# A change to a kernel

A Trainium2 kernel in Tile. Each change is traced through the code before it is run; then its result is given, and at the end why.

## The inputs

From the reference program:

~~~python
D_MODEL = 1024
BATCH = 1
SEQ = 1024
DEPTH = 2
LRU_WIDTH = D_MODEL
LRU_BLOCKS = 8
LRU_BLOCK = LRU_WIDTH // LRU_BLOCKS
CONV_WIDTH = 4
LRU_C = 8.0
HEAD_DIM = 64
N_Q_HEADS = D_MODEL // HEAD_DIM
N_KV_HEADS = 2
GQA_GROUP = N_Q_HEADS // N_KV_HEADS
ATTN_WIDTH = N_Q_HEADS * HEAD_DIM
KV_WIDTH = N_KV_HEADS * HEAD_DIM
WINDOW = 128
REL_BUCKETS = 32
REL_MAX_DIST = 128
CHUNK = 128
GMLP_WIDTH = 2 * D_MODEL
GMLP_GROUPS = 8
GMLP_GROUP_DIM = GMLP_WIDTH // GMLP_GROUPS
EPS = 1e-6
N_EVEN = (DEPTH + 1) // 2
N_ODD = DEPTH // 2
IN_A_SPLITS = (LRU_WIDTH, LRU_WIDTH, ATTN_WIDTH, KV_WIDTH, KV_WIDTH, ATTN_WIDTH)
IN_A_WIDTH = sum(IN_A_SPLITS)
OUT_A_WIDTH = LRU_WIDTH + ATTN_WIDTH
IN_C_WIDTH = 3 * GMLP_WIDTH
kernel_name = "hybrid_rglru_swa_sink_chunked_gmlp"
~~~

The reference program's inputs, by name, type and shape:

~~~text
x: float32 [1, 1024, 1024]
norm_a: float32 [1, 1024]
w_in_a: float32 [1, 1024, 4352]
conv_w: float32 [1, 4, 1024]
conv_b: float32 [1, 1024]
gate_a_w: float32 [1, 8, 128, 128]
gate_a_b: float32 [1, 1024]
gate_x_w: float32 [1, 8, 128, 128]
gate_x_b: float32 [1, 1024]
lru_lambda: float32 [1, 1024]
q_norm_g: float32 [1, 64]
k_norm_g: float32 [1, 64]
sinks: float32 [1, 16]
w_out_a: float32 [1, 2048, 1024]
rel_bias: float32 [32, 16]
norm_c: float32 [1, 1024]
w_in_c: float32 [1, 1024, 6144]
ln_v_g: float32 [1, 2048]
ln_v_b: float32 [1, 2048]
spatial_w: float32 [1, 8, 128, 128]
spatial_b: float32 [1, 8, 128]
w_out_c: float32 [1, 2048, 1024]
~~~

## The kernel

This version passes the check below. Parts that the changes do not touch are left out, as marked.

~~~python
import math
from contextlib import ExitStack
import numpy as np
import concourse.bass as bass
import concourse.tile as tile
from concourse import mybir
from concourse.masks import make_identity
from concourse._compat import with_exitstack
F32 = mybir.dt.float32
F32R = mybir.dt.float32r
AF = mybir.ActivationFunctionType
ALU = mybir.AluOpType
AX = mybir.AxisListType
ET = mybir.EngineType
P = 128
S = 1024
D = 1024
NT = S // P
KT = D // P
HD = 64
NH = 16
NKV = 2
EPS = 1e-6
SPLIT_STEPS = {2: 7, 3: 8, 4: 9, 6: 10}
NEG = -1.0e30
C_ZA, C_GA, C_Q, C_K, C_V, C_GB = 0, 1024, 2048, 3072, 3200, 3328
W_IN_A = 4352
GW = 2048
NDIST = 383
R_CONV_W, R_CONV_B, R_GAB, R_GXB, R_LAM = 0, 32, 40, 48, 56
N_ROWS = 64
def bc(ap, pos, n):
    dims = [list(d) for d in ap.ap]
    dims.insert(pos, [0, n])
    return bass.AP(tensor=ap.tensor, offset=ap.offset, ap=dims)
def flip(ap):
    dims = [list(d) for d in ap.ap]
    step, n = dims[-1]
    dims[-1] = [-step, n]
    return bass.AP(tensor=ap.tensor, offset=ap.offset + step * (n - 1), ap=dims)
def rows_bc(ap, n):
    return bass.AP(tensor=ap.tensor, offset=ap.offset, ap=[[0, P], [1, n]])
# ... lines 43 to 47 left out
):
    nc = tc.nc
    ctx.enter_context(tc.manual_schedule(engines={ET.PE}))
    w_in_a, w_out_a, w_in_c, w_out_c = w_in_a[0], w_out_a[0], w_in_c[0], w_out_c[0]
    x, out = x[0], out[0]
    const = ctx.enter_context(tc.tile_pool(name="const", bufs=1))
    big = ctx.enter_context(tc.tile_pool(name="big", bufs=16))
    wpool = ctx.enter_context(tc.tile_pool(name="wpool", bufs=5))
    rawpool = ctx.enter_context(tc.tile_pool(name="rawpool", bufs=2))
    ps = ctx.enter_context(tc.tile_pool(name="ps", bufs=8, space=bass.MemoryType.PSUM))
    dram = ctx.enter_context(tc.tile_pool(name="dram", bufs=1, space=bass.MemoryType.DRAM))
    def bank(name):
        return ps.tile([P, 512], F32, tag="p", name=name)
    def big_tile(dt, name):
        return big.tile([P, 2048], dt, tag="m", name=name)
    specs = []
    index = {}
    def add_spec(key, src):
        index[key] = len(specs)
        specs.append(src)
    def cols_k4(w, kh, c0):
        return w[kh * 512:(kh + 1) * 512, c0:c0 + 256].rearrange("(k p) c -> p k c", p=P)
    def cols_k8(w, c0):
        return w[:, c0:c0 + P].rearrange("(k p) c -> p k c", p=P)
    def cols_k2(w, r0, c0):
        return w[r0:r0 + 256, c0:c0 + 512].rearrange("(k p) c -> p k c", p=P)
# ... lines 74 to 89 left out
    def fetch_weights(i):
        for j in range(len(raws), min(i, last_spec[0]) + 1):
            raws[j] = rawpool.tile([P, specs[j].shape[1], specs[j].shape[2]], F32, tag="raw", name=f"raw{j}")
            nc.sync.dma_start(out=raws[j], in_=specs[j])
    def load_weights(i, prefetch=True):
        for j in range(len(wtiles), min(i, last_spec[0]) + 1):
            fetch_weights(j)
            hi = wpool.tile(list(raws[j].shape), F32R, tag="wh", name=f"wh{j}")
            lo = wpool.tile(list(raws[j].shape), F32R, tag="wl", name=f"wl{j}")
            nc.scalar.copy(out=hi, in_=raws[j])
            nc.vector.tensor_tensor(out=lo, in0=raws[j], in1=hi.bitcast(F32), op=ALU.subtract)
            wtiles.append((hi, lo))
            if prefetch:
                fetch_weights(j + 2)
    def weight(*key):
        i = index[key]
        load_weights(i + ahead[0])
        return wtiles[i]
    def mm3(acc, lh, ll, rh, rl, first, last, shared=False):
        nc.tensor.matmul(acc, lhsT=lh, rhs=rh, start=first, stop=False, skip_group_check=shared)
        nc.tensor.matmul(acc, lhsT=lh, rhs=rl, start=False, stop=False, skip_group_check=shared)
        nc.tensor.matmul(acc, lhsT=ll, rhs=rh, start=False, stop=last, skip_group_check=shared)
    ident = const.tile([P, P], F32, name="ident")
    make_identity(nc, ident)
    half_neg = const.tile([P, 8], F32, name="half_neg")
    nc.vector.memset(half_neg, -0.5)
    pair_ones = const.tile([P, 2], F32, name="pair_ones")
# ... lines 117 to 119 left out
    def power_rsqrt(dst, mean, width, name):
        m = small.tile([P, width], F32, tag="rsq", name=name)
        nc.vector.tensor_scalar(out=m, in0=mean[0], scalar1=mean[1], scalar2=EPS, op0=ALU.mult, op1=ALU.add)
        nc.gpsimd.tensor_tensor(out=dst, in0=m, in1=half_neg[:, :width], op=ALU.pow)
    small = ctx.enter_context(tc.tile_pool(name="small", bufs=4))
    def norm_rs(xt, t, pool):
        xs = pool.tile([P, D], F32, tag="x4k", name=f"nxs{t}", bufs=3)
        ss = small.tile([P, 1], F32, tag="nss", name=f"nss{t}")
        nc.scalar.activation(out=xs, in_=xt, func=AF.Square, accum_out=ss)
        rs = small.tile([P, 1], F32, tag="nrs", name=f"nrs{t}")
        power_rsqrt(rs, (ss, 1.0 / D), 1, f"nm{t}")
        return xs, rs
    def norm_mul(xt, xs, rs, gain, parts=1):
        n = D // parts
        for i in range(parts):
            sl = slice(i * n, (i + 1) * n)
            nc.vector.scalar_tensor_tensor(out=xs[:, sl], in0=xt[:, sl], scalar=rs, in1=gain[:, sl],
                                           op0=ALU.mult, op1=ALU.mult)
    def h_tiles(tag):
        return [[[big_tile(F32R, f"{tag}{part}{i}{j}").rearrange("p (k s) -> p k s", k=4) for j in range(2)]
                 for i in range(2)] for part in "hl"]
    def h_at(hs, k, s0, n):
        return hs[k // 4][s0 // 512][:, k % 4, s0 % 512:s0 % 512 + n]
    def norm_transpose(xs, name, hh, hl, t):
        for i in range(2):
            pt = bank(f"pt{name}_{i}")
            for k in range(4):
                nc.tensor.transpose(pt[:, k * P:(k + 1) * P], xs[:, (4 * i + k) * P:(4 * i + k + 1) * P], ident)
            src = pt.rearrange("p (k s) -> p k s", k=4)
            c0 = (t % 4) * P
            dst_h = hh[i][t // 4][:, :, c0:c0 + P]
            dst_l = hl[i][t // 4][:, :, c0:c0 + P]
            nc.scalar.copy(out=dst_h, in_=src)
            nc.vector.tensor_tensor(out=dst_l, in0=src, in1=dst_h.bitcast(F32), op=ALU.subtract)
    def proj_stationary_w(acc, key, hh, hl, s0, k0=0, k1=8):
        wh, wl = weight(*key)
        for k in range(k0, k1):
            mm3(acc, wh[:, k, :], wl[:, k, :], h_at(hh, k, s0, 512), h_at(hl, k, s0, 512),
                k == 0, k == 7)
    hh, hl = h_tiles("h")
    cols = const.tile([P, N_ROWS], F32, name="cols")
    sink_bc = const.tile([P, NH], F32, name="sink_bc")
    gk2 = const.tile([P, HD], F32, name="gk2")
    c_full = const.tile([P, 8], F32, name="c_full")
    c_half = const.tile([P, 8], F32, name="c_half")
    rdram = dram.tile([NH, 384], F32, name="rdram")
    x1dram = dram.tile([S, D], F32, name="x1dram")
    vdram = dram.tile([8, P, NT, 256], F32, name="vdram")
    ydram = dram.tile([8, P, 2, S], F32, name="ydram")
    p0 = ExitStack()
    pre = p0.enter_context(tc.tile_pool(name="pre", bufs=1, reuse_waits="tile"))
    xps = {}
    def load_x(t):
        if t % 2 == 0:
            xps[t // 2] = big_tile(F32, f"xp{t // 2}").rearrange("p (t c) -> p t c", t=2)
        xt = xps[t // 2][:, t % 2, :]
        nc.sync.dma_start(out=xt, in_=x[t * P:(t + 1) * P, :])
        return xt
    manual = tc.manual_schedule(engines={ET.Activation, ET.DVE, ET.Pool, ET.SP})
    manual.__enter__()
    xts = [load_x(0), load_x(1)]
    gain_a = pre.tile([P, D], F32, name="gain_a")
# ... lines 182 to 184 left out
    gq_bc = pre.tile([P, HD], F32, name="gq_bc")
    gk_bc = pre.tile([P, HD], F32, name="gk_bc")
# ... lines 187 to 190 left out
    v_tiles = [big_tile(F32R, f"vt{i}")[:, :1536].rearrange("p (b h c) -> p b h c", b=4, h=NKV) for i in range(2)]
    def kv_pass(t, w_part, h_part, first, last):
        if first:
            kst[t] = bank(f"pk{t}")
        hs = (hh, hl)[h_part]
        for kh in range(2):
            w = weight("kv", kh)[w_part]
            for k in range(4):
                kk = kh * 4 + k
                nc.tensor.matmul(kst[t][:, :256], lhsT=h_at(hs, kk, t * P, P), rhs=w[:, k, :],
                                 start=first and kk == 0, stop=last and kk == 7)
    def kv_raw(t):
        kraw = pre.tile([P, 256], F32, tag="kraw", name=f"kraw{t}", bufs=2)
# ... lines 204 to 207 left out
        sq = pre.tile([P, P], F32, tag="ksq", name=f"ksq{t}", bufs=2)
        nc.vector.tensor_tensor(out=sq, in0=kraw[:, :P], in1=kraw[:, :P], op=ALU.mult)
        ss = small.tile([P, 2], F32, tag="kss", name=f"kss{t}")
        nc.vector.tensor_reduce(out=ss, in_=sq.rearrange("p (h d) -> p h d", d=HD), axis=AX.X, op=ALU.add)
        rs = small.tile([P, 2], F32, tag="krs", name=f"krs{t}")
# ... lines 213 to 215 left out
    def k_norm(t):
        kraw, rs = kst[t]
        kn = pre.tile([P, 2, HD], F32, tag="kn", name=f"kn{t}", bufs=2)
        for h in range(2):
            nc.vector.scalar_tensor_tensor(out=kn[:, h, :], in0=kraw[:, h * HD:(h + 1) * HD],
                                           scalar=rs[:, h:h + 1], in1=gk2, op0=ALU.mult, op1=ALU.mult)
        ks_h = pre.tile([P, 2, 2, HD], F32R, tag="ks_h", name=f"ks_h{t}", bufs=2)
        ks_l = pre.tile([P, 2, 2, HD], F32R, tag="ks_l", name=f"ks_l{t}", bufs=2)
        nc.scalar.copy(out=ks_h, in_=bc(kn, 2, 2))
        nc.gpsimd.tensor_tensor(out=ks_l, in0=bc(kn, 2, 2), in1=ks_h.bitcast(F32), op=ALU.subtract)
        kst[t] = ks_h, ks_l
    def k_transpose(t, ks_h, ks_l):
        pt = bank(f"pkt{t}")
        for h in range(2):
            for r, ks in enumerate((ks_h, ks_l)):
                nc.tensor.transpose(pt[:, (2 * h + r) * P:(2 * h + r + 1) * P],
                                    ks[:, h].bitcast(F32).rearrange("p r d -> p (r d)"), ident)
        for h in range(2):
            nc.scalar.copy(out=kt[h][:, :, t * P:(t + 1) * P],
                           in_=pt[:, h * 256:(h + 1) * 256].rearrange("p (r s) -> p r s", r=2))
    def col(r0, n):
        return cols[:, r0 + n:r0 + n + 1]
    rel_ext = pre.tile([33, NH], F32, name="rel_ext")
    oh = pre.tile([33, NDIST + 1], F32, name="oh")
    rows = pre.tile([N_ROWS, P], F32, name="rows")
    nc.vector.memset(rel_ext, NEG)
    def load_consts():
        nc.sync.dma_start(out=sink_bc, in_=rows_bc(sinks[0], NH))
        nc.sync.dma_start(out=rel_ext[0:32, :], in_=rel_bias)
        nc.sync.dma_start(out=oh, in_=onehot)
        for r0, src in ((R_CONV_B, conv_b), (R_GAB, gate_a_b), (R_GXB, gate_x_b), (R_LAM, lru_lambda)):
            nc.sync.dma_start(out=rows[r0:r0 + 8, :], in_=src[0].rearrange("(k p) -> k p", p=P))
        nc.sync.dma_start(out=rows[R_CONV_W:R_CONV_W + 32, :],
                          in_=conv_w[0].rearrange("w (k p) -> (w k) p", p=P))
    def tail_consts():
        pb = bank("pb")
        nc.tensor.matmul(pb[:NH, :NDIST + 1], lhsT=rel_ext, rhs=oh, start=True, stop=True)
        rsb = pre.tile([NH, NDIST + 1], F32, name="rsb")
        nc.vector.tensor_copy(out=rsb, in_=pb[:NH, :NDIST + 1])
        nc.sync.dma_start(out=rdram, in_=rsb)
        pr = bank("pr")
        nc.tensor.transpose(pr[:, :N_ROWS], rows, ident[:N_ROWS, :N_ROWS])
        nc.vector.tensor_copy(out=cols, in_=pr[:, :N_ROWS])
    gb_acc = {}
    yb = [None] * 4
    def gb_step(c, f, half, khalf):
        if yb[c] is None:
            yb[c] = big_tile(F32, f"yb{c}").rearrange("p (f s) -> p f s", f=2)
        if khalf == 0:
            gb_acc[0] = bank(f"gb{c}_{f}_{half}")
        acc = gb_acc[0]
        proj_stationary_w(acc, ("gb", 2 * c + f), hh, hl, half * 512, khalf * 4, khalf * 4 + 4)
        return (yb[c][:, f, half * 512:(half + 1) * 512], acc) if khalf == 1 else None
    def gb_silu(c):
        nc.scalar.activation(out=yb[c], in_=yb[c], func=AF.Silu)
    def gb_part(c, f, half):
        for kh in range(2):
            evac = gb_step(c, f, half, kh)
        nc.scalar.copy(out=evac[0], in_=evac[1])
    def decay_consts():
        lam = cols[:, R_LAM:R_LAM + 8]
        sp = [const.tile([P, 8], F32, name=f"sp{i}") for i in range(5)]
# ... lines 278 to 295 left out
    def norm_next(t):
        if t < NT:
            xsr[t] = norm_rs(xts[t], t, pre)
    def mul_next(t):
        if t < NT:
            norm_mul(xts[t], *xsr[t], gain_a, parts=2 if t < 2 else 1)
    def transpose_next(t):
        if t < NT:
            norm_transpose(xsr[t][0], t, hh, hl, t)
# ... lines 305 to 352 left out
    at = p1.enter_context(tc.tile_pool(name="at", bufs=2, reuse_waits="tile"))
# ... lines 354 to 356 left out
    def bias_tile(hp):
        if hp not in bias_tiles:
            bt = at.tile([P, 2, 256], F32, tag="bias", name=f"bias{hp}")
            src = bass.AP(tensor=rdram.tensor, offset=rdram.offset + hp * 2 * 384,
                          ap=[[1, P], [384, 2], [1, 256]])
            nc.sync.dma_start(out=bt, in_=src)
            bias_tiles[hp] = bt
        return bias_tiles[hp]
    q_state = {}
    def q_step(hc, j):
        c, half = divmod(hc, 2)
        p, kh = divmod(j, 2)
        if kh == 0:
            q_state["acc"] = bank(f"pq{hc}_{p}")
        proj_stationary_w(q_state["acc"], ("q", c, p), hh, hl, half * 512, kh * 4, kh * 4 + 4)
        return kh == 1
    def q_parts(hc, p):
        acc = q_state["acc"]
        if p == 0:
            q_state[hc] = at.tile([P, 4, 4, P], F32R, tag="qs", name=f"qs{hc}"), []
        qs = q_state[hc][0]
        def block(p0):
            return flip(acc[p0:p0 + HD, :].rearrange("p (b s) -> p b s", b=4))
        sq = at.tile([P, 4, P], F32, tag="sq", name=f"sq{hc}_{p}", bufs=1)
# ... lines 381 to 387 left out
    def q_stats(hc, p, sq):
        acc = bank(f"st{hc}_{p}")
        for b in range(4):
            nc.tensor.matmul(acc[:, 2 * b:2 * b + 2], lhsT=sq[:, b, :], rhs=pair_ones, start=True, stop=True)
        m = small.tile([P, 8], F32, tag="qm", name=f"qm{hc}_{p}", bufs=2)
        rs = small.tile([P, 8], F32, tag="qrs", name=f"qrs{hc}_{p}", bufs=5)
        rms = small.tile([P, 8], F32, tag="qrms", name=f"qrms{hc}_{p}", bufs=5)
        nc.vector.tensor_scalar(out=m, in0=acc[:, :8], scalar1=1.0 / HD, scalar2=EPS, op0=ALU.mult, op1=ALU.add)
        nc.gpsimd.tensor_tensor(out=rs, in0=m, in1=half_neg, op=ALU.pow)
        nc.gpsimd.tensor_tensor(out=rms, in0=m, in1=rs, op=ALU.mult)
        q_state[hc][1].append((rs, rms))
    def att_bias(u):
        c, b = units[u]
        k0 = 0 if b else P
        e = at.tile([P, 4, 256], F32, tag="e", name=f"e{u}")
# ... lines 403 to 412 left out
    def att_s(u):
# ... lines 414 to 419 left out
        qs, norms = q_state[2 * c + b // 4]
        mx = small.tile([P, 4], F32, tag="mx", name=f"mx{u}")
        nm = small.tile([P, 4], F32, tag="nm", name=f"nm{u}")
        sums = small.tile([P, 4], F32, tag="sums", name=f"sums{u}")
# ... lines 424 to 440 left out
        es = small.tile([P, 4], F32, tag="es", name=f"es{u}")
        nc.vector.tensor_tensor(out=es, in0=sink_bc[:, 4 * c:4 * c + 4], in1=nm, op=ALU.add)
        st["nm"], st["sums"], st["es"] = nm, sums, es
    def att_exp(u):
        st = state[u]
        e = st["e"][:, :, st["k0"]:256]
        for h in range(4):
            nc.scalar.activation(out=e[:, h], in_=e[:, h], func=AF.Exp,
                                 bias=st["nm"][:, h:h + 1], accum_out=st["sums"][:, h:h + 1])
        nc.scalar.activation(out=st["es"], in_=st["es"], func=AF.Exp)
    def att_scale(u):
        st = state[u]
        e = st["e"][:, :, st["k0"]:256]
        den = small.tile([P, 4], F32, tag="den", name=f"den{u}")
        nc.vector.tensor_tensor(out=den, in0=st["sums"], in1=st["es"], op=ALU.add)
        nc.vector.reciprocal(out=den, in_=den)
        for h in range(4):
            nc.vector.tensor_scalar(out=e[:, h], in0=e[:, h], scalar1=den[:, h:h + 1], scalar2=None, op0=ALU.mult)
    def att_pt(u):
# ... lines 460 to 462 left out
        for half in range(0 if b else 1, 2):
# ... lines 464 to 466 left out
            ph = at.tile([P, 2, 2, P], F32R, tag=f"ph{half}", name=f"ph{u}_{half}", bufs=1)
            pl = at.tile([P, 2, 2, P], F32R, tag=f"pl{half}", name=f"pl{u}_{half}", bufs=1)
# ... lines 469 to 472 left out
    def att_pv(u):
# ... lines 474 to 487 left out
        ot = at.tile([P, 256], F32, tag="ot", name=f"ot{u}")
# ... lines 489 to 491 left out
    def att_out(u):
        c, b = units[u]
        acc, ot = state[u]["acc"], state[u]["ot"]
        nc.vector.tensor_tensor(out=ot[0:HD, :], in0=acc[0:HD, 0:256], in1=ot[0:HD, :], op=ALU.add)
        nc.vector.tensor_tensor(out=ot[HD:P, :], in0=acc[HD:P, 256:512], in1=ot[HD:P, :], op=ALU.add)
        y = yb[c][:, :, b * P:(b + 1) * P]
        nc.gpsimd.tensor_tensor(out=y, in0=flip(ot.rearrange("p (j s) -> p j s", j=2)), in1=y, op=ALU.mult)
        state[u] = None
    za0 = [None]
    mix_acc = {}
    def mix_a_part(n, kind, half, khalf):
        if khalf == 0:
            mix_acc[n, kind, half] = bank(f"{kind}{n}_{half}")
        proj_stationary_w(mix_acc[n, kind, half], (kind, n), hh, hl, half * 512, khalf * 4, khalf * 4 + 4)
    def mix_a_product(n, kind):
        for half in range(2):
            for kh in range(2):
                mix_a_part(n, kind, half, kh)
    def mix_a_first(b):
        if b == 0:
            za0[0] = big_tile(F32, "za0").rearrange("p (i s) -> p i s", i=2)
        i, half, kh = b // 4, (b // 2) % 2, b % 2
        mix_a_part(0, ("za", "ga")[i], half, kh)
        return (za0[0][:, i, half * 512:(half + 1) * 512], mix_acc[0, ("za", "ga")[i], half]) if kh else None
    NU = len(units)
    manual = tc.manual_schedule(engines={ET.Activation, ET.DVE, ET.Pool})
# ... lines 518 to 526 left out
    for t in range(NU + 2):
# ... lines 528 to 541 left out
        if 1 <= t <= NU:
            att_exp(t - 1)
        if new and c and b == 0:
            gb_silu(c)
        if new:
# ... lines 547 to 550 left out
        if 1 <= t <= NU:
            att_scale(t - 1)
        if new and b in SPLIT_STEPS:
            load_weights(SPLIT_STEPS[b] + 4 * c)
        if q_done:
# ... lines 556 to 562 left out
        if t >= 2:
            att_out(t - 2)
    manual.__exit__(None, None, None)
    p1.close()
    def load_x1(src, tiles):
        for i in range(len(tiles), len(tiles) + 2):
            xt = big_tile(F32, "x1").rearrange("p (t c) -> p t c", t=2)
            nc.sync.dma_start(out=xt, in_=src[i * 256:(i + 1) * 256, :].rearrange("(t p) c -> p t c", p=P))
            tiles.append(xt)
    def split_a(hi, lo, src):
        hi, lo = [part.rearrange("p (k s) -> p k s", k=2) for part in (hi, lo)]
        nc.scalar.copy(out=hi, in_=src)
        nc.vector.tensor_tensor(out=lo, in0=src, in1=hi.bitcast(F32), op=ALU.subtract)
        return hi, lo
    def split_b(src, name):
        hi = wpool.tile([P, 2, 512], F32R, tag="wh", name=f"wh_{name}")
        lo = wpool.tile([P, 2, 512], F32R, tag="wl", name=f"wl_{name}")
        nc.scalar.copy(out=hi, in_=src)
        nc.vector.tensor_tensor(out=lo, in0=src, in1=hi.bitcast(F32), op=ALU.subtract)
        return hi, lo
    def load_quarter(alloc, w, r0, nh):
        ts = []
        for j in range(2):
            ts.append(alloc(j))
            nc.sync.dma_start(out=ts[j], in_=cols_k2(w, r0 + 256 * j, nh * 512))
        return ts
    def raw_quarter(w, r0, nh, name):
        return load_quarter(lambda j: rawpool.tile([P, 2, 512], F32, tag="raw", name=f"{name}{j}"), w, r0, nh)
    def winograd(acc_tiles, pool_of, w, parts, b11, first_a, done, after):
        sub, add = ALU.subtract, ALU.add
        plan = [(0, False, (0, 0)), (1, False, (0, 0)), (1, False, (1, 1)), (0, True, (0, 1)), (1, True, (0, 1)),
                (0, True, (1, 1)), (0, True, (1, 0))]
        turns = [(i, n) for i in range(3) for n in range(2)] + [(i, n) for n in range(2) for i in (3, 4)] + \
            [(i, n) for i in (5, 6) for n in range(2)]
        needs = [[], ["b21"], ["b12"], ["b22"], [], ["b11"], ["b21"]]
        t = [b11[0], None]
        b = {}
        xs = {}
        loaded = [0]
        def load_b(s):
            while loaded[0] <= min(s, len(turns) - 1):
                i, n = turns[loaded[0]]
                for name in needs[i]:
                    kh, nh = int(name[1]) - 1, int(name[2]) - 1
                    b[n, name] = load_quarter(
                        lambda j: pool_of().tile([P, 2, 512], F32, tag="braw", name=f"{name}_{i}{n}_{j}", bufs=4),
                        w, parts[n][0] + kh * 512, nh)
                if (i, n) == (1, 0):
                    t[1] = load_quarter(lambda j: pool_of().tile([P, 2, 512], F32, tag="t1", name=f"b11_{j}", bufs=2),
                                        w, parts[1][0], 0)
                loaded[0] += 1
        def combine(eng, dst, p, q, op):
            for j in range(2):
                eng.tensor_tensor(out=dst[j], in0=p[j], in1=q[j], op=op)
        def quarter(n, kh, h):
            return [parts[n][1](2 * kh + j)[:, :, h * 512:(h + 1) * 512] for j in range(2)]
        def sums_a(n, i):
            a11, a21, a12, a22 = [quarter(n, kh, h) for kh in range(2) for h in range(2)]
            if i == 1:
                xs[n] = [pool_of().tile([P, 2, 512], F32, tag="x4k", name=f"sa{n}_{j}", bufs=3) for j in range(2)]
                combine(nc.vector, xs[n], a21, a22, add)
            elif i == 2:
                combine(nc.vector, a21, a11, a21, sub)
                combine(nc.vector, a11, xs[n], a11, sub)
            else:
                combine(nc.vector, a12, a12, a11, sub)
        early = {1: [(0, 1)], 2: [(0, 2)], 3: [(1, 1)], 4: [(1, 2)], 5: [(0, 4)], 7: [(1, 4)]}
        def sources(i, n):
            if i == 0:
                return quarter(n, 0, 0), b11[n]
            if i == 1:
                return quarter(n, 1, 0), b[n, "b21"]
            if i == 2:
                combine(nc.vector, t[n], b[n, "b12"], t[n], sub)
                return xs[n], t[n]
            if i == 3:
                combine(nc.vector, t[n], b[n, "b22"], t[n], sub)
                return quarter(n, 0, 0), t[n]
            if i == 4:
                return quarter(n, 1, 0), b[n, "b22"]
            if i == 5:
                combine(nc.vector, b[n, "b11"], t[n], b[n, "b11"], sub)
                return quarter(n, 0, 1), b[n, "b11"]
            combine(nc.vector, t[n], b[n, "b21"], t[n], sub)
            return quarter(n, 1, 1), t[n]
        def operands(s):
            load_b(s + 1)
            src_a, src_b = sources(*turns[s])
            pa, pb = [], []
            for j in range(2):
                if s == 0 and j == 0:
                    pa.append(first_a)
                else:
                    parts_tile = big_tile(F32R, f"wa{s}_{j}")
                    pa.append(split_a(parts_tile[:, :1024], parts_tile[:, 1024:], src_a[j]))
                pb.append(split_b(src_b[j], f"w{s}_{j}"))
            return pa, pb
        sets = {}
        manual = tc.manual_schedule(engines={ET.Pool, ET.SP})
        manual.__enter__()
        ops = operands(0)
        count = len(turns)
        for s, (i, n) in enumerate(turns):
            for args in early.get(s, []):
                sums_a(*args)
            nxt = operands(s + 1) if s + 1 < count else None
            pa, pb = ops
            bank_set, adds, (ih, nh) = plan[i]
            if not adds and n == 0:
                sets[bank_set] = [bank(f"m{s}_{m}") for m in range(4)]
            accs = sets[bank_set]
            order = [(j, m) for m in range(4) for j in range(2)] if s == count - 1 else \
                [(j, m) for j in range(2) for m in range(4)]
            for j, m in order:
                for k in range(2):
                    sl = slice(m * P, (m + 1) * P)
                    mm3(accs[m], pa[j][0][:, k, sl], pa[j][1][:, k, sl], pb[j][0][:, k, :], pb[j][1][:, k, :],
                        not adds and n == 0 and j == 0 and k == 0, n == 1 and j == 1 and k == 1, shared=True)
                if j == 1 and n == 1:
                    tok = 4 * ih + m
                    dst = acc_tiles[tok // 2][:, tok % 2, nh * 512:(nh + 1) * 512]
                    nc.vector.tensor_tensor(out=dst, in0=accs[m], in1=dst, op=add)
                    if i in (1, 4, 5, 6):
                        done(tok, nh, dst)
                after(s, j, m)
            ops = nxt
        manual.__exit__(None, None, None)
    ahead[0] = 4
    ya = [None] * 4
    p3 = ExitStack()
    ma = p3.enter_context(tc.tile_pool(name="ma", bufs=1, reuse_waits="tile"))
    def mix_a_conv(n):
        if n == 0:
            z = za0[0][:, 0, :]
        else:
            z = ma.tile([P, S], F32, tag="z", name=f"z{n}")
            for h in range(2):
                nc.scalar.copy(out=z[:, h * 512:(h + 1) * 512], in_=mix_acc[n, "za", h])
        xa = ma.tile([P, S], F32, tag="xa", name=f"xa{n}", bufs=2)
# ... lines 702 to 706 left out
    def mix_a_split(n, xa):
        xh = ma.tile([P, S], F32R, tag="xh", name=f"xh{n}")
        xl = ma.tile([P, S], F32R, tag="xl", name=f"xl{n}")
        nc.scalar.copy(out=xh, in_=xa)
        nc.vector.tensor_tensor(out=xl, in0=xa, in1=xh.bitcast(F32), op=ALU.subtract)
        return xa, xh, xl
    def mix_a_silu(n):
        sg = ma.tile([P, S], F32, tag="sg", name=f"sg{n}")
        if n % 2 == 0:
            ya[n // 2] = big_tile(F32, f"ya{n // 2}").rearrange("p (f s) -> p f s", f=2)
        y = ya[n // 2][:, n % 2, :]
        for h in range(2):
            sl = slice(h * 512, (h + 1) * 512)
            ga = mix_acc[n, "ga", h] if n else za0[0][:, 1, sl]
            nc.scalar.activation(out=sg[:, sl], in_=ga, func=AF.Sigmoid)
            nc.vector.tensor_tensor(out=y[:, sl], in0=ga, in1=sg[:, sl], op=ALU.mult)
        return y
    def mix_a_gates(n, xa, xh, xl):
        gr = ma.tile([P, 2, P], F32, tag="gr", name=f"gr{n}")
        nc.sync.dma_start(out=gr[:, 0, :], in_=gate_a_w[0, n])
        nc.sync.dma_start(out=gr[:, 1, :], in_=gate_x_w[0, n])
        gh = ma.tile([P, 2, P], F32R, tag="gh", name=f"gh{n}")
        gl = ma.tile([P, 2, P], F32R, tag="gl", name=f"gl{n}")
        nc.scalar.copy(out=gh, in_=gr)
        nc.vector.tensor_tensor(out=gl, in0=gr, in1=gh.bitcast(F32), op=ALU.subtract)
        r = ma.tile([P, S], F32, tag="r", name=f"r{n}", bufs=2)
        it = ma.tile([P, S], F32, tag="it", name=f"it{n}")
# ... lines 734 to 740 left out
    def mix_a_scan(n, r, it, xa):
        em = ma.tile([P, S], F32, tag="sg", name=f"em{n}")
        nc.scalar.activation(out=em, in_=r, func=AF.Tanh, scale=c_half[:, n:n + 1])
        nc.scalar.activation(out=r, in_=r, func=AF.Exp, scale=c_full[:, n:n + 1])
        nc.vector.scalar_tensor_tensor(out=em, in0=r, scalar=1.0, in1=em, op0=ALU.add, op1=ALU.mult)
        nc.gpsimd.tensor_tensor(out=it, in0=it, in1=xa, op=ALU.mult)
        nc.vector.scalar_tensor_tensor(out=r, in0=em, scalar=2.0, in1=em, op0=ALU.add, op1=ALU.mult)
        nc.scalar.activation(out=r, in_=r, func=AF.Sqrt, scale=-1.0)
        nc.vector.tensor_scalar(out=em, in0=em, scalar1=1.0, scalar2=None, op0=ALU.add)
        nc.vector.tensor_tensor(out=it, in0=it, in1=r, op=ALU.mult)
        nc.vector.tensor_tensor_scan(out=r, data0=em, data1=it, initial=0.0, op0=ALU.mult, op1=ALU.add)
        return r
    def mix_a_out(y, r):
        nc.gpsimd.tensor_tensor(out=y, in0=y, in1=r, op=ALU.mult)
    manual = tc.manual_schedule(engines={ET.Activation, ET.DVE})
# ... lines 756 to 788 left out
    r = mix_a_scan(7, *mix_a_gates(7, *split))
    b11 = raw_quarter(w_out_a, 1024, 0, "rawa")
    first = split_a(ma.tile([P, S], F32R, tag="xh", name="first_a0"), ma.tile([P, S], F32R, tag="xl", name="first_a1"),
                    yb[0][:, :, 0:512])
# ... lines 793 to 796 left out
    late = {"po": p4.enter_context(tc.tile_pool(name="po", bufs=1, reuse_waits="tile"))}
    h1h, h1l = [[None] * 2 for _ in range(2)], [[None] * 2 for _ in range(2)]
    st_all = const.tile([P, NT, 8, 6], F32, name="st_all")
    def v_stats(t, g, src):
        for i in range(2):
            nc.vector.bn_stats(out=st_all[:, t, g + i, :], in_=src[:, i * 256:(i + 1) * 256])
    def v_tile(t):
        acc = bank(f"v0_{t}")
        for k in range(8):
            wh, wl = weight("v", k // 2)
            mm3(acc, h_at(h1h, k, t * P, P), h_at(h1l, k, t * P, P), wh[:, k % 2, :], wl[:, k % 2, :],
                k == 0, k == 7)
        vst = late["vp"].tile([P, 1024], F32, tag="vst", name=f"vst{t}", bufs=4)[:, :512]
        nc.scalar.copy(out=vst, in_=acc)
        v_stats(t, 0, acc)
        nc.sync.dma_start(out=vdram[0:2, :, t, :].rearrange("g p c -> p g c"),
                          in_=vst.rearrange("p (g c) -> p g c", g=2))
    def x1_row(t):
        return x1[t // 2][:, t % 2, :]
    def norm_c_transpose(t):
        for hs, part in ((h1h, "h"), (h1l, "l")):
            for i in range(2):
                if hs[i][t // 4] is None:
                    hs[i][t // 4] = big_tile(F32R, f"g{part}{i}{t // 4}").rearrange("p (k s) -> p k s", k=4)
        norm_transpose(x1_row(t), f"c{t}", h1h, h1l, t)
    def x1_done(t, nh, dst):
        if nh == 1 - t // 4:
            xt = x1_row(t)
            nc.sync.dma_start(out=x1dram[t * P:(t + 1) * P, :], in_=xt)
            _, rs = norm_rs(xt, f"c{t}", late["po"])
            norm_mul(xt, xt, rs, late["gain_c"])
    def out_a_after(s, j, m):
        if s == 0 and j == 0 and m == 0:
            load_x1(x, x1)
        if s == 7 and (j, m) == (0, 0):
            late["gain_c"] = late["po"].tile([P, D], F32, tag="gain_c", name="gain_c")
            nc.sync.dma_start(out=late["gain_c"], in_=rows_bc(norm_c[0], D))
        if s == 12 and j == 1 and m in (1, 3):
            norm_c_transpose(m // 2)
        if s == 13 and j == 1 and m in (0, 1):
            norm_c_transpose(2 + m)
    b11_tile = big_tile(F32, "b11a").rearrange("p (j k s) -> p j k s", j=2, k=2)
    b11 = b11, load_quarter(lambda j: b11_tile[:, j], w_out_a, 0, 0)
    x1 = []
    load_x1(x, x1)
    winograd(x1, lambda: late["po"], w_out_a, [(1024, yb.__getitem__), (0, ya.__getitem__)], b11, first, x1_done,
             out_a_after)
    last_spec[0] = len(specs) - 1
    p4.close()
    p5 = ExitStack()
    late["vp"] = p5.enter_context(tc.tile_pool(name="vp", bufs=1, reuse_waits="tile"))
    for t in range(4):
        v_tile(t)
        norm_c_transpose(4 + t)
    (b11, b12), (b21, b22) = [[(h1h[i][j], h1l[i][j]) for j in range(2)] for i in range(2)]
    tsum = [[big_tile(F32R, f"t{i}{part}").rearrange("p (k s) -> p k s", k=4) for part in "hl"] for i in range(4)]
    whole = {}
    def token_sum(i):
        if i % 2 == 0:
            tiles = [late["vp"].tile([P, 1024], F32, tag=("vst" if i else f"vsum{j}"), name=f"t{i}w{j}",
                                     bufs=4 if i else 1) for j in range(2)]
            whole[i] = [tiles[k // 2][:, k % 2 * 512:(k % 2 + 1) * 512] for k in range(4)]
        elif i == 1:
            whole[1] = whole[3] = [late["vp"].tile([P, 512], F32, tag="sum", name=f"t1w{k}", bufs=4) for k in range(4)]
        p, q = ((b12, b11), (b22, 0), (b22, b12), (b21, 1))[i]
        for k in range(4):
            eng = nc.vector if k < 3 else nc.gpsimd
# ... lines 864 to 873 left out
    def token_sum_split(i):
        for k in range(4):
            hi, lo = [part[:, k, :] for part in tsum[i]]
            nc.scalar.copy(out=hi, in_=whole[i][k])
            nc.vector.tensor_tensor(out=lo, in0=whole[i][k], in1=hi.bitcast(F32), op=ALU.subtract)
    def v_operands(vc):
        raw = []
        for d in range(2):
            for kh in range(2):
                pool, tag = (late["vp"], f"raw{kh}") if d else (rawpool, "raw")
                raw.append(pool.tile([P, 4, 256], F32, tag=tag, name=f"rawv{vc}_{d}{kh}"))
                nc.sync.dma_start(out=raw[-1], in_=cols_k4(w_in_c, kh, GW + vc * 512 + d * 256))
        a11, a12, a21, a22 = raw
        sums, ops = [], []
        def make(i):
            if i == 2:
                sums.extend(late["vp"].tile([P, 4, 256], F32, tag=f"vsum{j}", name=f"vs{vc}_{j}") for j in range(2))
# ... lines 891 to 897 left out
            hi = wpool.tile([P, 4, 256], F32R, tag="wh", name=f"whv{vc}_{i}")
            lo = wpool.tile([P, 4, 256], F32R, tag="wl", name=f"wlv{vc}_{i}")
# ... lines 900 to 913 left out
    def run(steps):
        for f, *args in steps:
            f(*args)
    def v_chunk(vc, ops, steps):
        sets = [[bank(f"v{vc}_{j}_{i}") for i in range(2)] for j in range(3)]
        vs = [late["vp"].tile([P, 1024], F32, tag="vst", name=f"vst{vc}_{j}", bufs=4) for j in range(4)]
# ... lines 920 to 942 left out
    def group_operands(kind, g):
        c0 = (2 * GW if kind == "g" else 0) + g * 256
        raw = []
        for kh in range(2):
            raw.append(rawpool.tile([P, 4, 256], F32, tag="raw", name=f"raw{kind}{g}_{kh}"))
# ... lines 948 to 951 left out
        def add_up(i):
            sums.append(late["vp"].tile([P, 4, P], F32, tag="sum", name=f"s{i}{kind}{g}", bufs=4))
            p, q, op = ((a21, a22, ALU.add), (sums[0], a11, ALU.subtract), (a11, a21, ALU.subtract),
                        (a12, sums[1 % len(sums)], ALU.subtract))[i]
            nc.gpsimd.tensor_tensor(out=sums[i], in0=p, in1=q, op=op)
        def split(i):
            srcs = (a11, a12) if i == 0 else (a22,) if i == 3 else (sums[1], sums[0]) if i == 1 else sums[2:]
            hi = wpool.tile([P, 2, 4, P], F32R, tag="wh", name=f"wh{kind}{g}_{i}")
            lo = wpool.tile([P, 2, 4, P], F32R, tag="wl", name=f"wl{kind}{g}_{i}")
            for j, src in enumerate(srcs):
                nc.scalar.copy(out=hi[:, j], in_=src)
                nc.vector.tensor_tensor(out=lo[:, j], in0=src, in1=hi[:, j].bitcast(F32), op=ALU.subtract)
                ops.append((hi[:, j], lo[:, j]))
# ... lines 965 to 967 left out
    manual = tc.manual_schedule(engines={ET.Activation, ET.DVE, ET.Pool, ET.SP})
# ... lines 969 to 976 left out
        def load_next():
            if vc < 3:
                v_chunk_steps["next"] = v_operands(vc + 1)
            else:
                following.extend(group_operands(*order[0]))
                for i, part in {0: 2, 1: 2, 2: 3, 3: 3, 5: 5, 6: 6}.items():
                    steps.setdefault(part, []).extend(following[1].get(i, []))
        def make_next(i):
            v_chunk_steps["next"][1](i)
# ... lines 986 to 1002 left out
    gp = late["vp"] = p5.enter_context(tc.tile_pool(name="gp", bufs=1, reuse_waits="tile"))
    mv = const.tile([P, NT, 2], F32, name="mv")
    rstd = const.tile([P, NT], F32, name="rstd")
# ... lines 1006 to 1008 left out
    def group_prep(g):
        v = big_tile(F32, f"vg{g}").rearrange("p (t c) -> p t c", t=NT)
        nc.sync.dma_start(out=v, in_=vdram[g])
        lng = gp.tile([P, 256], F32, tag="lng", name=f"lng{g}")
        lnb = gp.tile([P, 256], F32, tag="lnb", name=f"lnb{g}")
        sb = gp.tile([P, P], F32, tag="sb", name=f"sb{g}", bufs=2)
        nc.sync.dma_start(out=lng, in_=rows_bc(ln_v_g[0, g * 256:(g + 1) * 256], 256))
        nc.sync.dma_start(out=lnb, in_=rows_bc(ln_v_b[0, g * 256:(g + 1) * 256], 256))
        nc.sync.dma_start(out=sb, in_=rows_bc(spatial_b[0, g], P))
        ws = gp.tile([P, P], F32, tag="ws", name=f"ws{g}")
        nc.sync.dma_start(out=ws, in_=spatial_w[0, g])
        return v, lng, lnb, sb, ws
    def group_mask(ws):
        nc.gpsimd.affine_select(out=ws, in_=ws, pattern=[[-1, P]], compare_op=ALU.is_ge, fill=0.0, base=0,
                                channel_multiplier=1)
    def group_ws(g, ws):
        pt = bank(f"pw{g}")
        nc.tensor.transpose(pt[:, :P], ws, ident)
        w2 = gp.tile([P, 2, P], F32R, tag="w2", name=f"w2{g}")
        nc.scalar.copy(out=w2[:, 0, :], in_=pt[:, :P])
        nc.vector.tensor_tensor(out=w2[:, 1, :], in0=pt[:, :P], in1=w2[:, 0, :].bitcast(F32), op=ALU.subtract)
        return w2.rearrange("p r t -> p (r t)")
    def group_norm(t, v, lng, lnb, vh, vl, eng):
        vv = v[:, t, :]
        nc.vector.scalar_tensor_tensor(out=vv, in0=vv, scalar=mv[:, t, 0:1], in1=lng,
                                       op0=ALU.subtract, op1=ALU.mult)
        nc.vector.scalar_tensor_tensor(out=vv, in0=vv, scalar=rstd[:, t:t + 1], in1=lnb,
                                       op0=ALU.mult, op1=ALU.add)
        nc.scalar.copy(out=vh[:, t, :], in_=vv)
        for i in [t - 1] * (t > 0) + [t] * (t == NT - 1):
            eng.tensor_tensor(out=vl[:, i, :], in0=v[:, i, :], in1=vh[:, i, :].bitcast(F32), op=ALU.subtract)
    def group_product(kind, g, ops, done, steps):
        accs = [bank(f"{kind}{g}_{i}") for i in range(3)]
        for i, (j, adds, bop) in enumerate(plan):
            acc = accs[j]
            (ah, al), (bh, bl) = ops[i], bops[bop]
            for k in range(4):
                mm3(acc, ah[:, k, :], al[:, k, :], bh[:, k, :], bl[:, k, :], not adds and k == 0, k == 3, shared=True)
            done(i, acc)
            run(steps.get(i, []))
    def group_gate(g, ops, steps):
        sg = big_tile(F32, f"sg{g}").rearrange("p (d h s) -> p d h s", d=2, h=2)
        c11, c12, c21, c22 = [sg[:, d, h, :] for d in range(2) for h in range(2)]
        def done(i, acc):
            if i in (0, 2, 3):
                nc.scalar.copy(out={0: c11, 2: c12, 3: c22}[i], in_=acc)
            elif i == 6:
                nc.scalar.activation(out=c21, in_=acc, func=AF.Silu)
            else:
                c = {1: c11, 4: c22, 5: c12}[i]
                nc.vector.tensor_tensor(out=c, in0=acc, in1=c, op=ALU.add)
                nc.scalar.activation(out=c, in_=c, func=AF.Silu)
        group_product("g", g, ops, done, steps)
        return sg
    def group_u(g, ops, sg, steps):
        us = [gp.tile([P, 512], F32, tag="ug", name=f"ug{g}_{i}", bufs=4) for i in range(4)]
        c11, c12, c21, c22 = us
        gates = [sg[:, d, h, :] for d in range(2) for h in range(2)]
        def done(i, acc):
            if i in (0, 2, 3):
                nc.scalar.copy(out={0: c11, 2: c12, 3: c22}[i], in_=acc)
            elif i == 6:
                nc.vector.tensor_tensor(out=c21, in0=acc, in1=gates[2], op=ALU.mult)
            else:
                j = {1: 0, 4: 3, 5: 1}[i]
                nc.vector.tensor_tensor(out=us[j], in0=acc, in1=us[j], op=ALU.add)
                nc.gpsimd.tensor_tensor(out=us[j], in0=us[j], in1=gates[j], op=ALU.mult)
        group_product("u", g, ops, done, steps)
        return us
    def group_spatial(g, d, half, ug, vhl, w2, sb):
        vh, vl = vhl
        y = gp.tile([P, 4, P], F32, tag="yt", name=f"yt{g}_{d}_{half}", bufs=2)
        avs, yys = [], []
        for i in range(2):
# ... lines 1083 to 1088 left out
            avs.append(acc.rearrange("p (c r t) -> p r c t", c=2, r=2))
            yys.append(y[:, 2 * i:2 * i + 2, :])
        for av, yy in zip(avs, yys):
            nc.vector.tensor_tensor(out=yy, in0=av[:, 0], in1=bc(sb, 1, 2), op=ALU.add)
# ... lines 1093 to 1095 left out
        nc.sync.dma_start(out=ydram[g, :, d, half * 512:(half + 1) * 512], in_=ug)
    yg = {}
    def load_y(g):
        yg[g] = big_tile(F32, f"yg{g}").rearrange("p (f s) -> p f s", f=2)
        nc.sync.dma_start(out=yg[g], in_=ydram[g])
    spatial = []
    for n, (kind, g) in enumerate(order):
        nxt, steps = following
        if kind == "g":
            v, lng, lnb, sb, ws = group_prep(g)
            w2 = []
            for i, args in enumerate(spatial):
                steps.setdefault(i, []).insert(i > 0, (group_spatial, *args))
            steps.setdefault(4, []).append((group_mask, ws))
            steps[5].append((lambda: w2.append(group_ws(g, ws)),))
            sg = group_gate(g, ops, steps)
        else:
            vh = gp.tile([P, NT, 256], F32R, tag="vh", name=f"vh{g}")
            vl = gp.tile([P, NT, 256], F32R, tag="vl", name=f"vl{g}")
            for i in range(8):
                steps.setdefault(i // 2 if g == 7 else min(i, 6), []).append(
                    (group_norm, i, v, lng, lnb, vh, vl, nc.gpsimd if g == 7 else nc.vector))
            us = group_u(g, ops, sg, steps)
            spatial = [(g, d, half, us[2 * d + half], (vh, vl), w2[0], sb)
                       for d, half in ((0, 0), (0, 1), (1, 1), (1, 0))]
        ops = nxt
        following = group_operands(*order[n + 2]) if n + 2 < len(order) else (None, {})
    load_y(0)
    for args in spatial:
        group_spatial(*args)
    manual.__exit__(None, None, None)
    b11 = raw_quarter(w_out_c, 0, 0, "rawc")
    load_y(1)
    first_tile = big_tile(F32R, "first_c")
    first = split_a(first_tile[:, :1024], first_tile[:, 1024:], yg[0][:, :, 0:512])
    b11_tile = big_tile(F32, "b11c").rearrange("p (j k s) -> p j k s", j=2, k=2)
    b11 = b11, load_quarter(lambda j: b11_tile[:, j], w_out_c, 1024, 0)
    for g in (4, 5):
        load_y(g)
    p5.close()
    sp = ctx.enter_context(tc.tile_pool(name="sp", bufs=1, reuse_waits="tile"))
    for g in (2, 3):
        load_y(g)
    x2 = []
    load_x1(x1dram, x2)
    def store(t, n, dst):
        nc.sync.dma_start(out=out[t * P:(t + 1) * P, n * 512:(n + 1) * 512], in_=dst)
    def out_c_after(s, j, m):
        if s < 2 and j == 0 and m == 0:
            load_y(6 + s)
        if s == 2 and j == 0 and m == 0:
            load_x1(x1dram, x2)
    winograd(x2, lambda: sp, w_out_c, [(0, yg.__getitem__), (1024, lambda g: yg[4 + g])], b11, first, store, out_c_after)
def distance_onehot():
    max_exact, buckets, max_dist, window = 16, 32, 128, 128
    oh = np.zeros((33, NDIST + 1), np.float32)
    for i in range(NDIST + 1):
        dist = 255 - i
        if 0 <= dist < window:
            if dist < max_exact:
                b = dist
            else:
                b = min(max_exact + int(math.log(dist / max_exact) / math.log(max_dist / max_exact)
                                        * (buckets - max_exact)), buckets - 1)
        else:
            b = buckets
        oh[b, i] = 1.0
    return oh
_INS = ['x', 'norm_a', 'w_in_a', 'conv_w', 'conv_b', 'gate_a_w', 'gate_a_b', 'gate_x_w', 'gate_x_b',
        'lru_lambda', 'q_norm_g', 'k_norm_g', 'sinks', 'w_out_a', 'rel_bias', 'norm_c', 'w_in_c', 'ln_v_g',
        'ln_v_b', 'spatial_w', 'spatial_b', 'w_out_c']
_OUTS = [((1, 1024, 1024), 'float32')]
def kernel(**inputs):
# ... lines 1169 to 1173 left out
    nc = _bacc.Bacc("TRN2", target_bir_lowering=False, num_devices=1, dynamic_dma_scratch_size=1024)
    arrays, args = {}, []
    given = {name: _np.ascontiguousarray(inputs[name]) for name in _INS}
    given["onehot"] = distance_onehot()
    for name, a in given.items():
        arrays[f"in_{name}_dram"] = a
        args.append(nc.dram_tensor(f"in_{name}_dram", a.shape, _mybir.dt.from_np(a.dtype), kind="ExternalInput").ap())
    for i, (shape, dtype) in enumerate(_OUTS):
        dt = _mybir.dt.from_np(_np.dtype(dtype))
        args.append(nc.dram_tensor(f"out_{i}_dram", shape, dt, kind="ExternalOutput").ap())
    with _tile.TileContext(nc, schedule_with_timeline_sim=True) as tc:
        trunk_kernel(tc, *args)
    r = _run(nc, [arrays], core_ids=[0])
    got = tuple(r.results[0][f"out_{i}_dram"] for i in range(len(_OUTS)))
    return got[0]
~~~

## The check

Each version is built for the chip and then run in the instruction-level simulator with its race detector on. The run must end, and the outputs must be finite and agree with the reference within bounds. A version can fail by a data race, a semaphore race, a deadlock, NaN or inf, wrong values, a read of memory that it has not written, or a refusal by the build. The simulator fills memory that was never written with NaN and refuses most reads of bytes that still belong to an earlier tile. Tile gives a tile its slot at its first write; tiles of one tag take their slots in the order in which the code first writes them, while other ready work may be reordered; a deadlock over slots is found when the kernel is built. The race detector takes semaphore waits and drains, with what follows from them, as order. Queue order serves between TensorE's matmuls and transposes, except in the row-tile case below; on another engine it does not order a compute instruction's write after an earlier compute instruction's read, whatever the distance. It also counts as data races, when nothing orders them, two engines on one PSUM bank and 32-partition quadrant, reads included; two matmuls from different row tiles of one tiling mode into one bank and quadrant; and two Pool instructions in which different Q7 cores both read or both write the same 16 partitions, the cores being counted from each operand's start partition. A wait on an engine's compute instruction covers its earlier compute instructions. Most reads of SBUF or PSUM bytes last written under another tensor's name are refused, padding included.

## Change 1, to the kernel above

~~~diff
--- before.py
+++ after.py
@@ -122,13 +122,18 @@
         nc.vector.tensor_scalar(out=m, in0=mean[0], scalar1=mean[1], scalar2=EPS, op0=ALU.mult, op1=ALU.add)
         nc.gpsimd.tensor_tensor(out=dst, in0=m, in1=half_neg[:, :width], op=ALU.pow)
     small = ctx.enter_context(tc.tile_pool(name="small", bufs=4))
-    def norm_rs(xt, t, pool):
+    def norm_square(xt, t, pool):
         xs = pool.tile([P, D], F32, tag="x4k", name=f"nxs{t}", bufs=3)
         ss = small.tile([P, 1], F32, tag="nss", name=f"nss{t}")
         nc.scalar.activation(out=xs, in_=xt, func=AF.Square, accum_out=ss)
+        return xs, ss
+    def norm_root(ss, t):
         rs = small.tile([P, 1], F32, tag="nrs", name=f"nrs{t}")
         power_rsqrt(rs, (ss, 1.0 / D), 1, f"nm{t}")
-        return xs, rs
+        return rs
+    def norm_rs(xt, t, pool):
+        xs, ss = norm_square(xt, t, pool)
+        return xs, norm_root(ss, t)
     def norm_mul(xt, xs, rs, gain, parts=1):
         n = D // parts
         for i in range(parts):
@@ -588,7 +593,7 @@
         return ts
     def raw_quarter(w, r0, nh, name):
         return load_quarter(lambda j: rawpool.tile([P, 2, 512], F32, tag="raw", name=f"{name}{j}"), w, r0, nh)
-    def winograd(acc_tiles, pool_of, w, parts, b11, first_a, done, after):
+    def winograd(acc_tiles, pool_of, w, parts, b11, first_a, done, after, finish):
         sub, add = ALU.subtract, ALU.add
         plan = [(0, False, (0, 0)), (1, False, (0, 0)), (1, False, (1, 1)), (0, True, (0, 1)), (1, True, (0, 1)),
                 (0, True, (1, 1)), (0, True, (1, 0))]
@@ -629,27 +634,25 @@
         early = {1: [(0, 1)], 2: [(0, 2)], 3: [(1, 1)], 4: [(1, 2)], 5: [(0, 4)], 7: [(1, 4)]}
         def sources(i, n):
             if i == 0:
-                return quarter(n, 0, 0), b11[n]
+                return quarter(n, 0, 0), b11[n], None
             if i == 1:
-                return quarter(n, 1, 0), b[n, "b21"]
+                return quarter(n, 1, 0), b[n, "b21"], None
             if i == 2:
-                combine(nc.vector, t[n], b[n, "b12"], t[n], sub)
-                return xs[n], t[n]
+                return xs[n], t[n], (b[n, "b12"], t[n])
             if i == 3:
-                combine(nc.vector, t[n], b[n, "b22"], t[n], sub)
-                return quarter(n, 0, 0), t[n]
+                return quarter(n, 0, 0), t[n], (b[n, "b22"], t[n])
             if i == 4:
-                return quarter(n, 1, 0), b[n, "b22"]
+                return quarter(n, 1, 0), b[n, "b22"], None
             if i == 5:
-                combine(nc.vector, b[n, "b11"], t[n], b[n, "b11"], sub)
-                return quarter(n, 0, 1), b[n, "b11"]
-            combine(nc.vector, t[n], b[n, "b21"], t[n], sub)
-            return quarter(n, 1, 1), t[n]
+                return quarter(n, 0, 1), b[n, "b11"], (t[n], b[n, "b11"])
+            return quarter(n, 1, 1), t[n], (b[n, "b21"], t[n])
         def operands(s):
             load_b(s + 1)
-            src_a, src_b = sources(*turns[s])
+            src_a, src_b, of = sources(*turns[s])
             pa, pb = [], []
             for j in range(2):
+                if of:
+                    nc.vector.tensor_tensor(out=src_b[j], in0=of[0][j], in1=of[1][j], op=sub)
                 if s == 0 and j == 0:
                     pa.append(first_a)
                 else:
@@ -658,14 +661,14 @@
                 pb.append(split_b(src_b[j], f"w{s}_{j}"))
             return pa, pb
         sets = {}
-        manual = tc.manual_schedule(engines={ET.Pool, ET.SP})
+        manual = tc.manual_schedule(engines={ET.Activation, ET.DVE, ET.Pool, ET.SP})
         manual.__enter__()
         ops = operands(0)
         count = len(turns)
         for s, (i, n) in enumerate(turns):
-            for args in early.get(s, []):
+            nxt = operands(s + 1) if s + 1 < count else None
+            for args in early.get(s + 1, []):
                 sums_a(*args)
-            nxt = operands(s + 1) if s + 1 < count else None
             pa, pb = ops
             bank_set, adds, (ih, nh) = plan[i]
             if not adds and n == 0:
@@ -686,6 +689,7 @@
                         done(tok, nh, dst)
                 after(s, j, m)
             ops = nxt
+        finish()
         manual.__exit__(None, None, None)
     ahead[0] = 4
     ya = [None] * 4
@@ -823,9 +827,18 @@
         if nh == 1 - t // 4:
             xt = x1_row(t)
             nc.sync.dma_start(out=x1dram[t * P:(t + 1) * P, :], in_=xt)
-            _, rs = norm_rs(xt, f"c{t}", late["po"])
-            norm_mul(xt, xt, rs, late["gain_c"])
+            ss = norm_square(xt, f"c{t}", late["po"])[1]
+            rs = []
+            norms.append([0, lambda: rs.append(norm_root(ss, f"c{t}")),
+                          lambda: norm_mul(xt, xt, rs[0], late["gain_c"])])
+    norms = []
+    def norms_step(least):
+        for one in norms:
+            one[0] += 1
+            if one[0] > least and len(one) > 1:
+                one.pop(1)()
     def out_a_after(s, j, m):
+        norms_step(1)
         if s == 0 and j == 0 and m == 0:
             load_x1(x, x1)
         if s == 7 and (j, m) == (0, 0):
@@ -840,7 +853,7 @@
     x1 = []
     load_x1(x, x1)
     winograd(x1, lambda: late["po"], w_out_a, [(1024, yb.__getitem__), (0, ya.__getitem__)], b11, first, x1_done,
-             out_a_after)
+             out_a_after, lambda: [norms_step(0) for _ in range(2)])
     last_spec[0] = len(specs) - 1
     p4.close()
     p5 = ExitStack()
@@ -1145,7 +1158,8 @@
             load_y(6 + s)
         if s == 2 and j == 0 and m == 0:
             load_x1(x1dram, x2)
-    winograd(x2, lambda: sp, w_out_c, [(0, yg.__getitem__), (1024, lambda g: yg[4 + g])], b11, first, store, out_c_after)
+    winograd(x2, lambda: sp, w_out_c, [(0, yg.__getitem__), (1024, lambda g: yg[4 + g])], b11, first, store, out_c_after,
+             lambda: None)
 def distance_onehot():
     max_exact, buckets, max_dist, window = 16, 32, 128, 128
     oh = np.zeros((33, NDIST + 1), np.float32)
~~~

### Trace

1. The hunks in order.
 - `norm_rs` is split into `norm_square` (tags `x4k`, `nss`) and `norm_root` (tags `nrs`, `rsq`).
 - `winograd` gains a `finish` parameter.
 - `sources` returns a third value naming the subtraction operands. `operands` performs that subtraction per `j`, before the splits.
 - `manual_schedule` in `winograd` grows from `{ET.Pool, ET.SP}` to include `ET.Activation` and `ET.DVE`.
 - The loop now calls `operands(s + 1)` first and then `sums_a` for `early.get(s + 1)`. Before, it called `early.get(s)` and then `operands(s + 1)`.
 - `finish()` runs before the manual region closes.
 - `x1_done` queues two lambdas in `norms`, and `norms_step` runs them from `out_a_after` and at the finish.
 - Both `winograd` calls pass a finish.

2. Does the split subtraction use the right operands?
 - For i = 2 the old call was `combine(nc.vector, t[n], b[n, "b12"], t[n], sub)`, which is t = b12 - t. The new tuple is `(b[n, "b12"], t[n])` with `out=src_b[j]` = t[n][j], so the result is the same.
 - For i = 3 it is b22 - t, for i = 5 it is t - b11 written into b11, and for i = 6 it is b21 - t. Each matches the old line.
 - The two j halves are separate tiles or separate slices, so interleaving them changes no value. This closes by equality of the operands.

3. Does the moved `sums_a` change the data that the splits read? The turns are 0:(0,0), 1:(0,1), 2:(1,0), 3:(1,1), 4:(2,0), 5:(2,1), 6:(3,0), 7:(4,0), 8:(3,1), 9:(4,1), 10:(5,0), 11:(5,1), 12:(6,0), 13:(6,1).
 - Old code order at the seam: trip 3 ran `early[3]`, then `operands(4)`.
 - New code order: trip 2 runs `operands(3)`, then `early[3]`; trip 3 runs `operands(4)`.
 - So `early[k]` still lies between `operands(k)` and `operands(k + 1)`. `early` has no key 0, and its last key, 7, is reached in trip 6. The in-place sums see the same values.

4. Are the C-side `yg` tiles present for the earlier call? `sums_a(1, 1)` now runs in trip 2 and reads `yg[6]` and `yg[7]`. `load_y(6 + s)` runs in `after` of trips 0 and 1, which precede it. This closes.

5. Slots of `braw` (4) under manual DVE and Activation.
 - `operands(3)` calls `load_b(4)`, whose two b12 tiles take the slots of b21 n=0. Those were last read in `operands(2)`.
 - `operands(4)` loads b12 n=1 over b21 n=1, last read in `operands(3)`.
 - `operands(5)` loads b22 n=0 over b12 n=0, last read in `operands(4)`.
 - `operands(10)` loads b11 n=1 over b22 n=1, last read in `operands(9)`. Every release lies earlier in code order.

6. Slots of `wh`/`wl` (5) and of `big` (16).
 - The splits of two turns hold four `wpool` slots. The fifth write, and later ones, wait only on matmuls of the previous turn, whose operands are already issued.
 - In `big`, yb takes 4, ya 4, x1 4 and `b11a` 1, which leaves 3 for `wa`: `wa0_1`, `wa1_0`, `wa1_1`.
 - `wa2_0` waits for turn 0's j=1 matmuls, or takes the slot of `b11a` once `operands(1)` has read it. `wa2_1` waits at most for turn 1's j=0 matmuls.
 - Those matmuls depend on nothing later on DVE. No cycle here.

7. Slots of `x4k`, `bufs=3`. The tiles come from `xs[n] = [pool_of().tile([P, 2, 512], F32, tag="x4k", name=f"sa{n}_{j}", bufs=3) for j in range(2)]`, and `combine(nc.vector, xs[n], a21, a22, add)` writes them first.
 - Trip 0 runs `early[1]`, (n, i) = (0, 1). DVE writes `sa0_0` and `sa0_1`, so 2 of 3 slots are held.
 - Trip 1 runs `early[2]`, (0, 2), which reads `xs[0]` in `combine(nc.vector, a11, xs[n], a11, sub)`.
 - Trip 2 runs `operands(3)` and then `early[3]`, (1, 1). DVE writes `sa1_0` into slot 3 and then has to write `sa1_1`. A fourth tile needs one of the earlier three to be released.

8. Question: is `sa0_0` or `sa0_1` finished by then? Turn 4 is (2, 0), and `sources` returns `xs[n], t[n], ...` for it. `operands(4)` then runs `split_a(..., src_a[j])`. That gives `nc.scalar.copy(out=hi, in_=src)` on Activation and `nc.vector.tensor_tensor(out=lo, in0=src, in1=hi.bitcast(F32), op=ALU.subtract)` on DVE, both reading `xs[0][j]`. `operands(4)` is called in trip 3, after `early[3]` of trip 2. Both old tiles are therefore still live at the write of `sa1_1`. `sa1_0` is live too, since its readers are `early[4]` and `operands(5)`.

9. Did this order matter before? The code order had the same inversion: `early[3]`, then `operands(4)`. DVE and Activation were not in the manual set, so the scheduler could hold `sa1_1` and issue the ready split of `sa0_0` first. That freed a slot. This accounts for the passing version with three slots.

10. With `engines={ET.Activation, ET.DVE, ET.Pool, ET.SP}` the DVE sequence is fixed as written:
 - write `sa1_0`;
 - write `sa1_1`, which needs a slot;
 - `early[4]` belongs to trip 3, after `operands(4)`;
 - `operands(4)`, j=0: the subtraction into t, then the `lo` subtraction reading `sa0_0`.
 The write of `sa1_1` waits for the release of `sa0_0`. That release needs a DVE instruction standing behind the write in the same fixed order. PE, SP and Pool cannot help, because the missing reader is on DVE. The cycle is closed.

11. Could another `x4k` tile, or an extra slot, alter the count? `nxs` tiles in pool `po` come only from `x1_done`, which requires `nh == 1 - t // 4`. The first `done` is in turn 3 (i = 1, ih = 0, nh = 0, tok 0 to 3) and needs nh = 1, so it creates none. The pool `po` is opened for this phase with `bufs=1`, and the tag overrides that with 3. All tiles of the tag have one size of 4 KiB, and `reuse_waits="tile"` adds no slot. The same sequence recurs in pool `sp` for the second call.

12. The deferred norms, briefly.
 - `ss`, `rs`, `xt` and `t` are locals of each `x1_done` call, so the lambdas bind properly.
 - The entry starts as `[0, f, g]`. `after` of the same m raises the count to 1, which is not above 1. The next call pops the root, and the one after pops the multiply.
 - Turn 13 handles m in the outer position, so the last entry (m=3) gets count 1. `finish` then runs two steps and drains both lambdas.
 - `norm_c_transpose` in turn 12 at m=1 uses rows 0 and 1; nh = 1 for those rows was produced by i = 4 in turn 9. Their norms were queued long before.
 - No fault appears here.

13. Weighing. The arithmetic, the loads and the deferred norms close. The `x4k` tag does not: four tiles over three slots, with the freeing DVE read placed after the fourth tile's DVE write inside a now fixed DVE order. It depends on no timing. The forecast is a deadlock over slots, found when the kernel is built, in the first `winograd`.

Verdict before the run: it deadlocks (chance of passing: 5 in 100).

### Result

The version deadlocked.

~~~text
DeadlockException: Deadlock detected!
Tile raw34_6705 (needed by I-6706, InstDMACopy from kernel.py::93) is waiting for a slot of tag 'raw' of pool 'rawpool' (bufs=2); all of that tag's slots are held by rawa0_5498, rawa1_5500.
Tile b22_30_0_5893 (needed by I-5894, InstDMACopy from kernel.py::592) is waiting for a slot of tag 'braw' of pool 'po' (bufs=4); all of that tag's slots are held by b12_20_0_5743, b12_20_1_5745, b12_21_0_5817, b12_21_1_5819.
Tile sa1_1_5762 (needed by I-5764, InstTensorTensor from kernel.py::621) is waiting for a slot of tag 'x4k' of pool 'po' (bufs=3); all of that tag's slots are held by sa0_0_5609, sa0_1_5610, sa1_0_5761.
If the tiles on a line above must be live at the same time, raise bufs= for their tag or give some of them another tag.
  line 1198, in kernel: with _tile.TileContext(nc, schedule_with_timeline_sim=True) as tc:
~~~

## Trying a fix

Steps 7 to 10 found this: `sa1_1_5762` lacks a slot in `x4k` (bufs=3), held by `sa0_0_5609`, `sa0_1_5610`, `sa1_0_5761`. The sum `(1, 1)` must follow `operands(4)` in code order. Moving it there keeps three slots and the manual engines.

~~~diff
--- before.py
+++ after.py
@@ -632,5 +632,5 @@
             else:
                 combine(nc.vector, a12, a12, a11, sub)
-        early = {1: [(0, 1)], 2: [(0, 2)], 3: [(1, 1)], 4: [(1, 2)], 5: [(0, 4)], 7: [(1, 4)]}
+        early = {1: [(0, 1)], 2: [(0, 2)], 4: [(1, 1), (1, 2)], 5: [(0, 4)], 7: [(1, 4)]}
         def sources(i, n):
             if i == 0:
~~~

Both readers of `sa0_0` and `sa0_1` now precede the write of `sa1_0`, so at most three `x4k` tiles are needed. `operands(4)` touches only n = 0 sums, and `operands(5)` still follows `(1, 1)`, so values hold. The `braw` and `raw` lines should be waits behind this one. No space is added. The remaining risk is a second cycle through `big`, `wpool` or the deferred norms, which the recount does not show. Chance of passing: 86 in 100.

The patched version passed the check.

The run confirms that moving `(1, 1)` behind `operands(4)` cures the deadlock in pool `po`, that the second `winograd` call builds too, and that the other two waits were only behind it; the patched version was not run on a chip. The words "must follow" above are too wide: with three slots and DVE in the fixed order, it is the write of `sa1_1` on DVE that must not stand ahead of the read there that frees `sa0_0`; the message also offers a higher `bufs=` or another tag, and neither was run. The sum loses its place before `operands(4)`, so its first half, for which a slot was free, can no longer run ahead of that turn's splits. No line of the change is given up. The new position has no trial apart from the full check.

## Why change 1 failed

The rule that decides: on an engine whose order is fixed, a first write that needs a slot must not precede the last read on that engine that frees it. It comes from the code and the message. Before the change DVE and Activation lay outside the manual set, so the ready split could likely go ahead of the blocked sum.

On a chip. The build stops while the instructions are being ordered, so no program exists and nothing reaches a chip.

The trace in hindsight. The forecast was right, and steps 7, 8 and 10 decided it. Step 9's account of the old scheduler remains likely, as no run shows its order.

Step 12 is false in "in turn 12 at m=1 uses rows 0 and 1": `norm_c_transpose(m // 2)` takes row 0 at m=1 and row 1 at m=3. Its conclusion stands. Step 6 is off by one in "The fifth write, and later ones, wait": with five slots per tag and four held, the fifth write (`w2_0`) takes the fifth slot, and the sixth (`w2_1`) is the first that needs a slot of turn 0. Its conclusion stands too.

The patched version keeps the deferred norms, the per-`j` subtraction and the four-engine manual set, which bears out the conclusions of steps 2, 6 and 12 for the check.

To carry over. When an engine is added to a manual schedule, count each tag's live tiles in written order: a first write that needs a slot must not stand ahead, on that engine, of the last read that frees the slot.
